# A change to a kernel

A Trainium2 kernel in Tile. Each change is traced through the code before it is run; then its result is given, and at the end why.

## The inputs

From the reference program:

~~~python
D_MODEL = 1024
BATCH = 1
SEQ = 1024
DEPTH = 2
N_MIXERS = 2
N_A = (DEPTH + 1) // 2
N_B = DEPTH // 2
N_META = 16
EXPAND = 2
E_CONV = EXPAND * D_MODEL
CONV_WIDTH = 3
E_MLSTM = EXPAND * D_MODEL
N_HEADS = 4
DV = E_MLSTM // N_HEADS
DK = DV // 2
QK = N_HEADS * DK
CHUNK = 64
RMS_EPS = 1e-6
kernel_name = "hybrid_shortconv_mlstm_interleaved"
_drawn_inputs = setup_inputs
def setup_inputs(seed: int = 0) -> dict:
    key = jax.random.key(seed)
    ks = jax.random.split(key, 12)
    f32 = jnp.float32
    x = jax.random.normal(ks[0], (BATCH, SEQ, D_MODEL), f32)
    meta_tokens = jax.random.normal(ks[1], (N_META, D_MODEL), f32)
    norm_w = 1.0 + 0.05 * jax.random.normal(ks[2], (DEPTH, D_MODEL), f32)
    conv_in_w = jax.random.normal(ks[3], (N_A, D_MODEL, 4 * E_CONV), f32) * D_MODEL ** -0.5
    conv_w = jax.random.normal(ks[4], (N_A, CONV_WIDTH, E_CONV), f32) * CONV_WIDTH ** -0.5
    conv_out_w = jax.random.normal(ks[5], (N_A, E_CONV, D_MODEL), f32) * E_CONV ** -0.5
    n_in = 2 * QK + 3 * E_MLSTM + 2 * N_HEADS
    mlstm_in_w = jax.random.normal(ks[6], (N_B, D_MODEL, n_in), f32) * D_MODEL ** -0.5
    i_bias = 0.1 * jax.random.normal(ks[7], (N_B, N_HEADS), f32)
    f_bias = jnp.linspace(3.0, 6.0, N_HEADS, dtype=f32)[None, :] + 0.1 * jax.random.normal(ks[8], (N_B, N_HEADS), f32)
    mlstm_gate_b = jnp.concatenate([i_bias, f_bias], axis=-1)
    mlstm_head_norm_w = 1.0 + 0.05 * jax.random.normal(ks[9], (N_B, E_MLSTM), f32)
    mlstm_out_w = jax.random.normal(ks[10], (N_B, E_MLSTM, D_MODEL), f32) * E_MLSTM ** -0.5
    final_norm_w = 1.0 + 0.05 * jax.random.normal(ks[11], (D_MODEL,), f32)
    return {"x": x, "meta_tokens": meta_tokens, "norm_w": norm_w, "conv_in_w": conv_in_w,
            "conv_w": conv_w, "conv_out_w": conv_out_w, "mlstm_in_w": mlstm_in_w,
            "mlstm_gate_b": mlstm_gate_b, "mlstm_head_norm_w": mlstm_head_norm_w,
            "mlstm_out_w": mlstm_out_w, "final_norm_w": final_norm_w}
def setup_inputs(seed=0):
    import zlib
    import numpy as np
    out = dict(_drawn_inputs(seed))
    spreads = {}
    factors = {'mlstm_head_norm_w': 4.128}
    for name, (base, spread) in spreads.items():
        noise = np.random.default_rng([zlib.crc32(name.encode()), seed]).standard_normal(out[name].shape)
        drawn = base * np.exp(spread * noise) if base else spread * noise
        out[name] = __import__('jax').numpy.asarray(drawn.astype(out[name].dtype))
    for name, factor in factors.items():
        out[name] = (out[name] * factor).astype(out[name].dtype)
    return out
~~~

## The kernel

This version passes the check below. Parts that the changes do not touch are left out, as marked.

~~~python
from contextlib import ExitStack
from copy import copy
from functools import partial
import concourse.bass as bass
import concourse.tile as tile
from concourse import bass_isa, mybir
from concourse._compat import with_exitstack
F32 = mybir.dt.float32
F16 = mybir.dt.float16
I32 = mybir.dt.int32
AF = mybir.ActivationFunctionType
ALU = mybir.AluOpType
AX = mybir.AxisListType
PSUM = bass.MemoryType.PSUM
DRAM = bass.MemoryType.DRAM
P = 128
# ... lines 17 to 25 left out
DV = 512
NC = 4
CHUNK = SEQ // NC
EPS = 1e-6
HALF = 512
RISE = 18
SPLIT0 = ((slice(0, 264), slice(264, 528)), (slice(528, 784), slice(784, 1040)))
SPLIT1 = tuple(tuple(slice(NMETA + p * 512 + i * 256, NMETA + p * 512 + (i + 1) * 256) for i in range(2)) for p in range(2))
WT = 12
UT = 7
QKV_SCALE = 2.0 ** -16
TINY = 2.0 ** -100
OPS = ("P1", "P2", "P6", "P5", "P7", "P3", "P4")
PASSES = ((0, 0), (0, 1), (1, 0))
def pair(t, *idx):
    return tuple(x[idx] for x in t)
@with_exitstack
def trunk(ctx, tc, hx, wci, wco, wqk, wv, woz, wg, wmo, cw, nw, gb, hnw, fnw, out):
    nc = tc.nc
    const = ctx.enter_context(tc.tile_pool(name="const", bufs=1))
    small = ctx.enter_context(tc.tile_pool(name="small", bufs=4))
    wraw = ctx.enter_context(tc.tile_pool(name="wraw", bufs=3))
    wsum = ctx.enter_context(tc.tile_pool(name="wsum", bufs=2))
    whl = ctx.enter_context(tc.tile_pool(name="whl", bufs=5))
    big = ctx.enter_context(tc.tile_pool(name="big", bufs=1))
    bounce = ctx.enter_context(tc.tile_pool(name="bounce", bufs=4, space=DRAM))
    spreading = {}
    class Largest:
        def __init__(self, mx, name, k=1, by_dram=False):
            if mx.shape[1] > k:
                m1 = small.tile([P, 2], F32, tag="m1", name=f"m0_{name}")[:, :k]
                nc.vector.tensor_reduce(out=m1, in_=mx.rearrange("p (k n) -> p k n", k=k), axis=AX.X, op=ALU.max)
                mx = m1
            self.name, self.all = name, []
            for i in range(k):
                if "psum" in spreading and not by_dram:
                    t = spreading["psum"](f"all_{name}_{i}")[:, :P]
                    nc.tensor.matmul(t, mx[:, i : i + 1].broadcast_to([P, P]), ident, start=True, stop=True)
                else:
                    row = bounce.tile([1, P], F32, tag="row", name=f"row_{name}_{i}")
                    nc.sync.dma_start(row.rearrange("o (p n) -> (o p) n", n=1), mx[:, i : i + 1])
                    t = spreading["pool"].tile([P, P], F32, tag="all", name=f"all_{name}_{i}")
                    nc.sync.dma_start(t, row.partition_broadcast(P))
                self.all.append(t)
        def get(self):
            m1 = small.tile([P, 2], F32, tag="m1", name=f"m1_{self.name}")[:, : len(self.all)]
            for i, t in enumerate(self.all):
                nc.vector.tensor_reduce(out=m1[:, i : i + 1], in_=t, axis=AX.X, op=ALU.max)
            return m1
    def exponent(mx, name):
        m1 = (mx if isinstance(mx, Largest) else Largest(mx, name)).get()
        nc.vector.tensor_scalar(out=m1, in0=m1, scalar1=TINY, scalar2=None, op0=ALU.max)
        e = small.tile([P, 1], I32, tag="e", name=f"e_{name}")
        nc.vector.tensor_scalar(out=e, in0=m1.bitcast(I32), scalar1=0x7F800000, scalar2=None, op0=ALU.bitwise_and)
        return e
    def block_scale(mx, t, name):
        e = exponent(mx, name)
        s = small.tile([P, 1], F32, tag="s", name=f"s_{name}", bufs=8)
        inv = small.tile([P, 1], F32, tag="inv", name=f"inv_{name}", bufs=8)
        nc.vector.tensor_scalar(out=s.bitcast(I32), in0=e, scalar1=-1.0, scalar2=float((254 + t) << 23), op0=ALU.mult, op1=ALU.add)
        nc.vector.tensor_scalar(out=inv.bitcast(I32), in0=e, scalar1=float(t << 23), scalar2=None, op0=ALU.subtract)
        return s, inv
    def times(a, b, name, tag="ds"):
        t = small.tile([P, 1], F32, tag=tag, name=name, bufs=8)
        nc.vector.tensor_scalar(out=t, in0=a, scalar1=b, scalar2=None, op0=ALU.mult)
        return t
    def absmax(out_, in_, axis=AX.X):
        nc.vector.tensor_reduce(out=out_, in_=in_, axis=axis, op=ALU.max, apply_absolute_value=True)
    def split(dst, raw, s, eng=None, only=("hi", "lo")):
        hi, lo = dst
        if "hi" in only:
            if s is None:
                nc.scalar.copy(hi, raw)
            else:
                nc.scalar.activation(hi, raw, AF.Identity, scale=s)
        if "lo" in only:
            if s is None:
                (eng or nc.vector).tensor_tensor(out=lo, in0=raw, in1=hi, op=ALU.subtract)
            else:
                nc.vector.scalar_tensor_tensor(out=lo, in0=raw, scalar=s, in1=hi, op0=ALU.mult, op1=ALU.subtract)
    class Unit:
# ... lines 107 to 117 stand in the diff
        def load(self, which=(0, 1)):
            self.r = self.r or [None, None]
            for i in which:
# ... lines 121 to 131 stand in the diff
            if len(self.seen) == self.mx.shape[1]:
                if self.by_call:
                    self.m0 = small.tile([P, 1], F32, tag="m0", name=f"m0_{self.name}", bufs=2)
                    nc.vector.tensor_reduce(out=self.m0, in_=self.mx, axis=AX.X, op=ALU.max)
                else:
                    self.top = Largest(self.mx, self.name, by_dram=self.raws is not None)
        def spread(self):
            self.top = Largest(self.m0, self.name)
        def largest_in(self, *quarters):
            if self.mx is None:
                self.mx = small.tile([P, 4], F32, tag="mx4", name=f"mx_{self.name}", bufs=1)
            for i in quarters:
                absmax(self.mx[:, i : i + 1], self.r[i // 2][:, i % 2, :])
            self.found(quarters)
        def scales(self):
            self.s, self.inv = block_scale(self.top, WT, self.name)
            if self.layer is not None:
                self.ds = times(self.inv, inv_u[self.layer], f"ds_{self.name}")
        def sum(self, i):
            (a11, a12), (a21, a22) = ([r[:, x, :] for x in range(2)] for r in self.r)
            if i % 2 == 0:
                self.sums.append(wsum.tile([P, 2, 512], F32, tag="sum", name=f"s{i}_{self.name}"))
            t = self.sums[i // 2]
            s1, s2 = self.sums[0][:, 1, :], self.sums[0][:, 0, :]
            o, a, b, op = ((s1, a21, a22, ALU.add), (s2, s1, a11, ALU.subtract), (t[:, 0, :], a11, a21, ALU.subtract), (t[:, 1, :], a12, s2, ALU.subtract))[i]
            nc.gpsimd.tensor_tensor(out=o, in0=a, in1=b, op=op)
        def operands(self, step, *only):
            only = only or ("hi", "lo")
            if step == "a":
                self.put(self.r[0], ("P1", "P2"), step, only)
            elif step == "b":
                self.put(self.sums[0], ("P6", "P5"), step, only)
            elif step == "c":
                self.put(self.sums[1], ("P7", "P3"), step, only)
            elif self.a21:
                self.put(self.r[1], ("A21", "P4"), step, only)
            else:
                self.put(self.r[1][:, 1:2, :], ("P4",), step, only)
        def stages(self):
            if self.plain:
                if self.r is None:
                    self.load()
                yield
                if self.mx is None:
                    self.largest()
                yield
                self.scales()
                yield
                for step in "ad":
                    if step not in self.rooms:
                        self.operands(step)
                    yield
                return
# ... lines 185 to 191 stand in the diff
                    self.sum(i)
            yield
            for step in "abcd":
                self.operands(step)
                yield
    class GateUnit:
        def __init__(self, src, name):
            self.src, self.name, self.left = src, name, 2
        def stages(self):
            raw = wraw.tile([P, 2, 512], F32, tag="raw", name=f"raw_{self.name}")[:, 0, :]
            nc.sync.dma_start(raw, self.src)
            mx = small.tile([P, 2], F32, tag="mx", name=f"mx_{self.name}")[:, 0:1]
            absmax(mx, raw)
            top = Largest(mx, self.name)
            yield
            self.s, self.inv = block_scale(top, WT, self.name)
            self.w = whl.tile([P, 2, 512], F16, tag="whi", name=f"whl_{self.name}").rearrange("p a (k c) -> p (a k) c", c=128)
            split((self.w[:, :, 0:64], self.w[:, :, 64:128]), raw.rearrange("p (k c) -> p k c", c=64), self.s)
            yield
    units = {}
    order = []
    def announce(key, unit, by_steps=True):
        units[key] = unit
        if by_steps:
            order.append(unit)
        else:
            unit.left = 0
    def all_stages():
        for u in order:
            for _ in u.stages():
                u.left -= 1
                yield
    prep = all_stages()
    def step():
        next(prep, None)
    def ready(key):
        u = units[key]
        while u.left:
            step()
        return u
    def take(key):
        ready(key)
        return units.pop(key)
    class Operands:
        def __init__(self, groups, spare=None, s=None, t1=0):
            self.first = t1
            self.q = [list(q) + [None] for q, _ in groups]
            for q, t in zip(self.q, spare or [q[3] for q in self.q]):
                q[4] = t
            self.dst = [d for _, d in groups]
            self.s = s
        def hi(self, x, i, gs=None):
            for g in gs or range(len(self.q)):
                o, q = self.dst[g][x][0], self.q[g][i]
                if self.s is None:
                    nc.scalar.copy(o, q)
                else:
                    nc.scalar.activation(o, q, AF.Identity, scale=self.s)
        def lo(self, x, i, gs=None, eng=None):
            for g in gs or range(len(self.q)):
                (o_hi, o), q = self.dst[g][x], self.q[g][i]
                if self.s is None:
                    (eng or nc.vector).tensor_tensor(out=o, in0=q, in1=o_hi, op=ALU.subtract)
                else:
                    nc.vector.scalar_tensor_tensor(out=o, in0=q, scalar=self.s, in1=o_hi, op0=ALU.mult, op1=ALU.subtract)
        def put(self, x, i):
            for g in range(len(self.q)):
                self.hi(x, i, (g,))
                self.lo(x, i, (g,))
        def sub(self, o, a, b, eng, gs=None):
            for g in gs or range(len(self.q)):
                q = self.q[g]
                (eng or nc.vector).tensor_tensor(out=q[o], in0=q[a], in1=q[b], op=ALU.subtract)
        def t1(self, eng=None, gs=None):
            self.sub(self.first, 1, 0, eng, gs)
        def t2(self, eng=None):
            self.sub(4, 3, self.first, eng)
        def t3(self, eng=None):
            self.sub(1, 3, 1, eng)
        def t4(self, eng=None):
# ... lines 272 to 301 left out
    for j in range(NJ):
        announce(f"xc{j}", Unit(wci[2 * j], f"xc{j}", a21=j == 0, layer=0, plain=j == 0))
        announce(f"zb{j}", Unit(wci[2 * j + 1], f"zb{j}", a21=j == 0, layer=0, plain=j == 0))
        G = j // 4 - 1
        if j % 4 == 0 and j > 0 and G < 2 or j == NJ - 1:
            for g in (2, 3) if j == NJ - 1 else (G,):
                for i in range(2):
                    announce(f"co{g}_{i}", Unit(wco[g, i], f"co{g}_{i}"), (g, i) != (NG - 1, 1))
    for hd in range(NH + 1):
        if hd == 0:
            announce("g", GateUnit(wg, "g"))
        if hd < NH:
            for which in (1, 0) if hd == 0 else (0, 1):
                announce(f"{'qk'[which]}{hd}", Unit(wqk[which, hd], f"{'qk'[which]}{hd}", which == 1), hd > 0)
# ... lines 316 to 318 left out
        if hd < NH:
            for i in range(2):
                announce(f"v{hd}_{i}", Unit(wv[hd, i], f"v{hd}_{i}", True), hd > 0 or i > 0)
            for which in range(2):
                for i in range(2):
                    announce(f"{'oz'[which]}{hd}_{i}", Unit(woz[which, hd, i], f"{'oz'[which]}{hd}_{i}", layer=1))
# ... lines 325 to 334 left out
    ident16 = const.tile([P, P], F16, name="ident16")
# ... lines 336 to 342 left out
    spreading["pool"] = l0.enter_context(tc.tile_pool(name="largest", bufs=3, side="right", reuse_waits="tile"))
    nws, inv_u, s_u = [], [], []
    with tc.tile_pool(name="rise", bufs=1, space=PSUM) as p:
        spreading["psum"] = lambda name: p.tile([P, 512], F32, name=name)
        rise = p.tile([P, P], F32, name="rise")
        for _ in range(RISE // 2):
            nc.tensor.matmul(rise, ones, ones, start=True, stop=True)
        for i in range(2):
            mx = small.tile([P, 1], F32, tag="mx", name=f"mx_nw{i}")
            absmax(mx, nw_sb[:, i, :])
            s, inv = block_scale(mx, UT, f"nw{i}")
# ... lines 354 to 362 left out
        for _ in range(RISE - RISE // 2):
            nc.tensor.matmul(rise, ones, ones, start=True, stop=True)
        del spreading["psum"]
    class Rstd:
        def __init__(self, tmp, acc, n, blocks, name, sums=None):
            self.tmp, self.acc, self.n, self.blocks, self.name = tmp, acc, n, blocks, name
            self.sums = acc[:, 1024 - blocks :] if sums is None else sums[:, :blocks]
            self.opened, self.r, self.banks = False, None, set()
        def add(self, term, blocks, last):
            for i, b in enumerate(blocks):
                mm(self.sums[: self.n, b : b + 1], term[:, i * self.n : (i + 1) * self.n], ones[:, :1], not self.opened, last)
                self.opened = True
        def root(self, blocks=None):
# ... lines 376 to 379 left out
            nc.scalar.activation(r, self.sums[: self.n, b], AF.Sqrt, scale=1.0 / D, bias=eps[: self.n])
# ... lines 381 to 391 left out
        def beside(self, acc):
            other = copy(self)
            other.acc, other.banks = acc, set()
# ... lines 395 to 400 left out
    class Normed:
        def __init__(self, pool, i, cols, name, spare=None):
            self.i, self.cols = i, cols
            n = cols[0].stop - cols[0].start
            self.rooms = tiles = [pool.tile([P, 2, 2, 2, n], F32, name=f"u32_{name}_{r}") for r in range(2)]
# ... lines 406 to 421 left out
    class Squares:
        def __init__(self, pool, w, name):
            self.pool, self.w, self.name = pool, w, name
            self.room = pool.tile([P, 2, 2, w], F32, name=f"ssq_{name}")
            self.sums, self.terms = [None, None], [[], []]
            self.quarters, self.squares = [], []
        def square(self):
            nh, hv = self.quarters.pop(0)
            if self.sums[nh] is not None:
                sq = self.pool.tile([P, 2, self.w], F32, tag="sq", name=f"sq_{self.name}", bufs=3)
                self.squares.append((nh, sq))
            else:
                self.sums[nh] = sq = self.room[:, nh]
                self.terms[nh].append(sq)
            nc.scalar.activation(sq, hv, AF.Square)
        def add(self, eng):
            nh, sq = self.squares.pop(0)
            o = self.sums[nh]
            eng.tensor_tensor(out=o, in0=o, in1=sq, op=ALU.add)
# ... lines 441 to 445 left out
    def pool(stack, name, **kw):
        return stack.enter_context(tc.tile_pool(name=name, reuse_waits="tile", **{"bufs": 1, **kw}))
# ... lines 448 to 452 left out
    with l0:
# ... lines 454 to 468 left out
        uo0 = [[tuple(p.tile([P, 2, TH], F16, name=f"u0_{r}_{x}_{i}") for x in ("hi", "lo")) for i in range(len(OPS))] for r, p in enumerate((kept_pool, ub_b))]
# ... lines 470 to 480 left out
        with ExitStack() as n0:
            nt = pool(n0, "nt0")
            b12 = tuple(nt.tile([P, 4, TH], F16, name=f"b12_{x}") for x in ("hi", "lo"))
# ... lines 484 to 504 left out
            def product(acc, a, b, fresh):
                feed(
                    spans(acc), lambda kt: pair(unit.ops[a], slice(None), slice(kt * P, (kt + 1) * P)),
                    lambda kt, c: pair(u.dst[kt // 2][b], slice(None), kt % 2, c), 4, fresh,
                )
            with by_hand(mybir.EngineType.PE):
# ... lines 511 to 522 left out
                zb, following = units["zb0"], units["xc1"]
                zb.by_call = following.by_call = True
                zb.load((0,))
# ... lines 526 to 553 left out
                zb.load((1,))
# ... lines 555 to 569 left out
                zb.largest((0,))
# ... lines 571 to 576 left out
                zb.largest((1,))
# ... lines 578 to 585 left out
                zb.spread()
# ... lines 587 to 615 left out
                following.largest((0,))
# ... lines 617 to 620 left out
                following.largest((1,))
# ... lines 622 to 643 left out
        gt = tuple(tmp.tile([P, 7, 2, TH], F16, name=f"g_{x}") for x in ("hi", "lo"))
        def project(name, on11, on12, on21, on22):
            unit = take(name)
            ops = unit.ops
# ... lines 648 to 650 left out
            def run(x, acc, fresh):
                i = OPS.index(x)
                feed(spans(acc), lambda kt: pair(ops[x], slice(None), slice(kt * P, (kt + 1) * P)), lambda kt, c: pair(uo0[kt // 2][i], slice(None), kt % 2, c), 4, fresh)
# ... lines 654 to 676 left out
        def conv_tile(j, g, between):
            xt = row_tile("xz", f"x_{j}")
            c2 = []
            project(
                f"xc{j}",
# ... lines 682 to 690 left out
            if j == NJ - 1:
                for un in range(2):
                    units[f"co3_{un}"].largest()
# ... lines 694 to 706 left out
            project(
                f"zb{j}",
# ... lines 709 to 713 left out
        class Lane:
            def __init__(self, ops, new, pieces, quarter):
                self.ops, self.new, self.pieces, self.quarter = ops, new, pieces, quarter
        def add_product(name, groups, inv_g, copies, hook=None, direct_in=None, order=None):
            by_products = isinstance(inv_g, dict)
            taken = {}
            for un, gi in order or [(un, gi) for un in range(2) for gi in range(len(groups))]:
                lanes = groups[gi]
                if un not in taken:
                    unit = units.pop(f"{name}_{un}") if by_products else take(f"{name}_{un}")
                    taken[un] = unit.ops, None if by_products else times(unit.inv, inv_g, f"ds_{name}_{un}")
# ... lines 725 to 727 left out
                ops, ds = taken[un]
                if by_products:
                    ds = inv_g[un, gi]
                def run(op, lanes, accs, fresh):
                    for lane, acc in zip(lanes, accs):
                        for pieces in lane.pieces(acc):
                            for n in range(6):
                                (q, kt), passes = ((n // 2, n % 2), ((0, 0), (1, 0), (0, 1))) if by_products else ((n % 3, n // 3), PASSES)
                                a, b = passes[q]
                                for o, m, cols, opens in pieces:
                                    mm(
                                        o, ops[op][a][:, kt * 256 + m * P : kt * 256 + (m + 1) * P], lane.ops[op][b][:, kt, cols],
# ... lines 740 to 784 left out
        def whole_lane(ops, m):
            return Lane(
                ops, lambda name: used(acc_tile(name)),
# ... lines 788 to 790 left out
        def part_lane(ops, split):
            n = split[0].stop - split[0].start
            return Lane(
                ops, lambda name: acc_tile(name)[:, :, :n],
# ... lines 795 to 805 left out
        def conv_out(G, inv_g, hook=None):
            add_product(f"co{G}", [[whole_lane(ops_in(gt), m) for m in range(2)]], inv_g, copy_two, hook)
        def group_ops(G, g32, mxg):
            s, inv = block_scale(mxg, WT, f"g{G}")
            if G == 3:
                flat = g32.rearrange("p e a n -> p e (a n)")
                for cs, ops in zip(SPLIT0, part_ops):
                    moving_ops([([flat[:, 2 * kh : 2 * kh + 2, c] for kh in range(2) for c in cs], ops)], s, nc.gpsimd)
# ... lines 814 to 821 left out
        for j in range(NJ):
# ... lines 823 to 826 left out
            if j == NJ - 1:
                early = pool(ahead, "ahead", side="right")
                for un in range(2):
                    unit = units[f"co3_{un}"]
                    unit.raws = [early.tile([P, 2, 512], F32, name=f"early_{un}_{i}") for i in range(2)]
# ... lines 832 to 838 left out
            absmax(m_new[:, jj : jj + 1], g_new[:, jj].rearrange("p a n -> p (a n)"))
# ... lines 840 to 856 left out
        uo = tuple(ub.tile([P, 7, 4, HALF], F16, name=f"u1_{x}") for x in ("hi", "lo"))
        um = ub.tile([P, KT, 48], F16, name="um")
# ... lines 859 to 862 left out
        free = [t for ops in uo0[0] for t in ops]
        def kept_tile(dtype=F16, n=TOK):
            t = free.pop().rearrange("p a n -> p (a n)")
            return (t.bitcast(F32) if dtype == F32 else t)[:, :n]
        kt_ = tuple([kept_tile() for _ in range(2)] for _ in range(2))
        qt = tuple([kept_tile(n=SEQ) for _ in range(2)] for _ in range(2))
# ... lines 869 to 871 left out
        def kept_at(which, mh, nh):
            t, off = {"k": (kt_, NMETA), "q": (qt, 0)}[which]
            return tuple(x[mh][:, off + nh * HALF : off + (nh + 1) * HALF] for x in t)
# ... lines 875 to 882 left out
        def plain(ops, mh, kt, sl=slice(0, P)):
            x = (("P1", "P2"), ("A21", "P4"))[mh][kt // 4]
            o = (kt % 4) * P
            return pair(ops[x], slice(None), slice(o + sl.start, o + sl.stop))
        def meta_products(ops, pm, opened=False):
            for mh in range(2):
                for kt in range(KT):
                    w = plain(ops, mh, kt)
# ... lines 891 to 893 left out
        def meta_keys(pm, name):
# ... lines 895 to 898 left out
            for mh in range(2):
                keep(tuple(x[mh][:, :NMETA] for x in kt_), k32[:, mh])
# ... lines 901 to 909 left out
        def decays(hd, room):
            dec = room[:, : SEQ - CHUNK].rearrange("p (c n) -> p c n", c=NC - 1)
            nc.sync.dma_start(room[:, : SEQ - CHUNK], i_d[hd : hd + 1, NMETA + CHUNK :].partition_broadcast(P))
            return dec
        def room(x):
            t = uo[0][:, OPS.index(x)]
            return t[:, 0:2], t[:, 2:4]
        units["co3_1"].rooms = {"a": room("P7"), "b": room("P4"), "c": room("P3"), "d": room("P6")}
# ... lines 918 to 936 left out
        u32 = Normed(nt, 1, halves, "b", [x.room.rearrange("p a b n -> p (a b n)")[:, : 2 * HALF].rearrange("p (a n) -> p a n", a=2) for x in sqs])
# ... lines 938 to 943 left out
        for unit in (k_unit, q_unit, v_unit):
            unit.by_call = True
# ... lines 946 to 948 left out
        rstds, rs, at = [None, None], [None, None], [None, None]
        def square(part):
            sqs[part].square()
        def add(part, eng):
            sqs[part].add(eng)
# ... lines 954 to 981 left out
        plan = {
            (0, 0, "P2"): [(square, 0), (k_unit.largest, (0,))],
            (0, 0, "P6"): [(table,)],
            (0, 0, "P5"): [(k_unit.largest, (1,))],
# ... lines 986 to 995 left out
            (0, 1, "P2"): [(k_unit.operands, "a"), (q_unit.load, (1,)), (square, 1), (u32.gain, 2, second), (q_unit.largest, (0,)), (k_sum, 2)],
            (0, 1, "P6"): [(rooted, 0), (k_sum, 3)],
            (0, 1, "P5"): [(spread, 0), (copied, 0), (scale, 0, 0, first), (scale, 2, 0, first, pool_)],
            (0, 1, "P7"): [(u.hi, "P1", 0, first), (scale, 0, 0, second), (scale, 2, 0, second, pool_), (q_unit.largest, (1,))],
# ... lines 1000 to 1013 left out
        with by_hand(mybir.EngineType.PE):
# ... lines 1015 to 1030 left out
            def run(which, x, i, fresh=False):
                ops = unit_of[which].ops[x]
                feed(
                    [(acc[which][:, i], slice(None))], lambda kt: pair(ops, slice(None), slice(kt * P, (kt + 1) * P)),
                    lambda kt, c: pair(u_ops[x], slice(None), kt, c), 4, fresh,
                )
            def copy_acc(which, i, t):
                nc.scalar.activation(t, acc[which][:, i], AF.Identity, scale=qkv)
            def axpy(which, i, t):
                nc.vector.scalar_tensor_tensor(out=t, in0=acc[which][:, i], scalar=qkv, in1=t, op0=ALU.mult, op1=ALU.add)
            more = rs[0][:, :HALF]
            of = {("k", 0, 0): w_tiles[0], ("q", 0, 0): w_tiles[1], ("k", 1, 1): w_tiles[2], ("q", 1, 1): more, ("k", 0, 1): w_tiles[0], ("q", 0, 1): w_tiles[1]}
            def kept(which, mh, nh):
                v = of[which, mh, nh]
                keep(kept_at(which, mh, nh), v)
                if which == "q":
                    for c, run in ((1, slice(CHUNK, HALF)),) if nh == 0 else ((2, slice(0, CHUNK)), (3, slice(CHUNK, HALF))):
                        nc.scalar.copy(qd[c][:, mh], v[:, run])
            rooms = [[cpp.tile([P, 528], F32, tag="cp", name=f"c_{x}{i}").bitcast(F16)[:, :1024].rearrange("p (a n) -> p a n", a=2) for i in range(2)] for x in "kq"]
            k_unit.rooms["c"], q_unit.rooms["c"] = rooms
# ... lines 1051 to 1098 left out
            sq_rooms = [nt.tile([P, 2, 264], F32, tag="sq", name=f"d_{i}", bufs=3).rearrange("p a n -> p (a n)").bitcast(F16) for i in range(3)]
            k_unit.rooms["d"] = [t[:, :1024].rearrange("p (a n) -> p a n", a=2) for t in sq_rooms[:2]]
            q_unit.rooms["d"] = [sq_rooms[2][:, i * 512 : (i + 1) * 512].rearrange("p (a n) -> p a n", a=1) for i in range(2)]
            v_unit.load()
            run("k", "P3", 1)
            rows = [t.rearrange("p a b c n -> p (a b c n)") for t in u32.rooms]
            left = [t[:, 3 * TOK :] for t in rows]
            rows = [t[:, i * TOK : (i + 1) * TOK] for t in rows for i in range(3)]
            gate, real = sqs[0].room.rearrange("p a b n -> p (a b n)")[: 32 + NH, :TOK], slice(NMETA, TOK)
# ... lines 1108 to 1116 left out
            nc.scalar.activation(ga, gf, AF.Abs)
            k_unit.operands("d")
            q_unit.operands("d")
            v_unit.largest()
# ... lines 1121 to 1165 left out
            meta_products(k_unit.ops, km, True)
# ... lines 1167 to 1201 left out
    def project(name, sc, on11, on12, on21, on22, fresh_tile=w_tile, tokens_out=False, extra=None, during=None):
        unit = take(name)
        ops, s = unit.ops, unit.s
# ... lines 1205 to 1207 left out
        def run(x, acc, fresh):
            if not tokens_out:
                feed([(acc, slice(None))], lambda kt: pair(ops[x], slice(None), slice(kt * P, (kt + 1) * P)), lambda kt, c: pair(u_ops[x], slice(None), kt, c), 4, fresh)
                return
            for kt in range(4):
                for q, (a, b) in enumerate(PASSES):
                    for t in range(4):
                        mm(
                            acc[:, t * P : (t + 1) * P], u_ops[x][b][:, kt, t * P : (t + 1) * P], ops[x][a][:, kt * P : (kt + 1) * P],
# ... lines 1217 to 1248 left out
        if extra:
            extra(ops)
# ... lines 1251 to 1253 left out
    v_m, kw_m, p_m = (spots[0].bitcast(F16)[:NR, i : i + n] for i, n in ((0, DV), (DV, 256), (DV + 256, CHUNK)))
    one_m = one.tile([NR, 1], F16, name="one_m")
# ... lines 1256 to 1259 left out
    ones16 = one.tile([P, 1], F16, name="ones16")
    nc.vector.memset(ones16, 1.0)
    def q_or_k(hd, which, ip=None):
        if which == 0:
            dec = decays(hd, ip.tile([P, SEQ - CHUNK], F32, name=f"dec{hd}"))
        def at(mh, nh):
            return kept_at("qk"[which], mh, nh)
        def kept(mh, nh):
            def f(v):
                keep(at(mh, nh), v)
                if which == 0:
# ... lines 1271 to 1273 left out
        def kept_acc(acc, ds):
            keep_acc(at(1, 0), acc)
            if which == 0:
                nc.vector.scalar_tensor_tensor(out=qd[1][:, 1], in0=acc[:, CHUNK:], scalar=QKV_SCALE, in1=dec[:, 0], op0=ALU.mult, op1=ALU.mult)
        def meta_k(ops):
            pm = s_tile(f"km{hd}")[:, :96]
            meta_products(ops, pm)
            meta_keys(pm, f"k32_{hd}")
        return project(
            f"{'qk'[which]}{hd}",
# ... lines 1284 to 1288 left out
            extra=meta_k if which else None,
        )
    def score_units(hd, s_q, s_k):
        mx = small.tile([P, 2, 2], F32, tag="mxqk", name=f"mxqk{hd}", bufs=1)
        for i, t in enumerate((qt, kt_)):
            for mh in range(2):
                absmax(mx[:, i, mh : mh + 1], t[0][mh])
        mq = Largest(mx.rearrange("p a b -> p (a b)"), f"qk{hd}", 2).get()
# ... lines 1297 to 1319 left out
    def values(hd, at, during):
        v = tuple(at.tile([P, 8, DV], F16, name=f"v{x}_{hd}") for x in ("hi", "lo"))
        kv = small.tile([P, 2], F32, tag="kv", name=f"kv{hd}", bufs=2)
        for un in range(2):
# ... lines 1324 to 1327 left out
            def meta_v(ops):
                pm = s_tile(f"vm{hd}_{un}")
                meta_products(ops, pm[:, :96])
                sums = pm[:, :96].rearrange("p (m n) -> p m n", m=2)
                v32 = small.tile([P, 2, NMETA], F32, tag="k32", name=f"v32_{hd}_{un}", bufs=2)
                nc.scalar.activation(v32, sums[:, :, 32:48], AF.Identity, scale=qkv)
                nc.vector.scalar_tensor_tensor(out=v32, in0=sums[:, :, 0:NMETA], scalar=qkv, in1=v32, op0=ALU.mult, op1=ALU.add)
# ... lines 1335 to 1359 left out
    class Attention:
# ... lines 1361 to 1367 left out
        def weighted_keys(self):
# ... lines 1369 to 1373 left out
            for c in range(NC - 1):
                ps = s_tile(f"kw{hd}_{c}")
                room = n32[0][:, 0] if c == 0 else n32[1][:, 1 + c]
                t = tuple(room.bitcast(F16).rearrange("p (x b n) -> p x b n", x=2, b=2)[:, x] for x in range(2))
# ... lines 1378 to 1387 left out
        def decayed_queries(self, c):
            t = tuple(self.at.tile([P, 2, CHUNK], F16, tag=f"qd{x}", name=f"qd{x}{self.hd}_{c}", bufs=2) for x in ("hi", "lo"))
            split(t, qd[c], self.c_q)
            self.qdc[c] = t
        def weights(self, c):
# ... lines 1393 to 1412 left out
            p = tuple(at.tile([P, CHUNK + P], F16, tag=f"p{x}", name=f"p{x}{hd}_{c}", bufs=3) for x in ("hi", "lo"))
# ... lines 1414 to 1425 left out
        def state(self, v, c):
# ... lines 1427 to 1444 left out
            t = tuple(at.tile([P, 2, DV], F16, tag=f"st{x}", name=f"st{x}{hd}_{c}", bufs=2) for x in ("hi", "lo"))
# ... lines 1446 to 1507 left out
        def norms(self, half, km):
# ... lines 1509 to 1524 left out
            nc.scalar.activation(den, pd, AF.Abs)
# ... lines 1526 to 1533 left out
    class Gates:
        def __init__(self, hd, zt, mxh):
            self.hd, self.zt, self.mxh = hd, zt, mxh
        def apply(self, which, un, mh, nh, t, eng=None):
            et = 2 * un + mh
            nv = n32[nh][:, et, :]
            if which == 0:
# ... lines 1541 to 1546 left out
        def magnitude(self, et, nh):
            absmax(self.mxh[:, 4 * nh + et : 4 * nh + et + 1], n32[nh][:, et, :])
        def run(self, which, un, during=None):
            name = f"{'oz'[which]}{self.hd}_{un}"
            fn = AF.Silu if which else AF.Sigmoid
            def done(mh, nh):
                def f(t):
                    nc.scalar.activation(t, t, fn)
                    self.apply(which, un, mh, nh, t)
                return f
            def done_acc(acc, ds):
                t = self.zt(f"f_{name}")
                nc.scalar.activation(t, acc, fn, scale=ds)
                self.apply(which, un, 1, 0, t)
# ... lines 1561 to 1568 left out
    def whole_lane(ops, m):
        return Lane(
            ops, acc_tile, lambda acc: [[(acc, m, slice(None), True)]],
            lambda un, mh, nh: h[:, mh * 4 + un * 2 + m, halves[nh]],
        )
    def part_lane(ops, split):
        return Lane(
            ops, lambda name: acc_tile(name).rearrange("p (a n) -> p a n", a=2),
# ... lines 1577 to 1579 left out
    def last_products(gates, zp, gp):
# ... lines 1581 to 1583 left out
        def room(x, i):
            t = uo[i][:, oi[x]]
            return t[:, 0:2], t[:, 2:4]
        def rooms32(x, i):
            return [r.bitcast(F32) for r in room(x, i)]
        unit = take(f"z{hd}_1")
        ops, ds = unit.ops, unit.ds
        units[f"mo{hd}_0"].rooms = {"b": room("P1", 0), "c": room("P1", 1), "d": room("P5", 0)}
        step()
        def run(x, acc, fresh):
            feed([(acc, slice(None))], lambda kt: pair(ops[x], slice(None), slice(kt * P, (kt + 1) * P)), lambda kt, c: pair(u_ops[x], slice(None), kt, c), 4, fresh)
# ... lines 1595 to 1602 left out
        gt1 = gp.tile([P, 2, 7, 2, n], F16, name="mg_last")
        gt0 = uo[1][:, 2:6].rearrange("p a b c -> p (a b c)")[:, : 2 * 7 * 2 * n].rearrange("p (x o k c) -> p x o k c", x=2, o=7, k=2)
        gs = {}
        for part, g, (spare, first) in ((1, gt1, rooms32("P6", 0)), (0, gt0, rooms32("P3", 0))):
            ops_g = {x: tuple(g[:, y, i] for y in range(2)) for i, x in enumerate(OPS)}
# ... lines 1608 to 1610 left out
        sums = {}
# ... lines 1612 to 1617 left out
        def square(part, quarter, by_ones=False):
            nh, hv = quarter
            fresh = (part, nh) not in sums
            if fresh:
                sums[part, nh] = places.pop(0)
            sq = sums[part, nh] if fresh else squares.pop(0)
# ... lines 1624 to 1626 left out
            elif not fresh:
                adds[part].append((sums[part, nh], sq))
        def add(part, eng):
            to, sq = adds[part].pop(0)
            eng.tensor_tensor(out=to, in0=to, in1=sq, op=ALU.add)
            squares.append(sq)
        def total(part, nh, term=None):
            term = sums[part, nh] if term is None else term
# ... lines 1635 to 1652 left out
        with by_hand(mybir.EngineType.PE):
# ... lines 1654 to 1709 left out
            def finish1():
                for nh in range(2):
                    total(1, nh, sums[1, nh])
# ... lines 1713 to 1792 left out
    for hd in range(NH):
# ... lines 1794 to 1815 left out
        with ExitStack() as st:
            gp = pool(st, f"gp{hd}")
            gt = tuple(gp.tile([P, 7, 2, HALF], F16, name=f"mg{x}_{hd}") for x in ("hi", "lo"))
# ... lines 1819 to 1825 left out
def _layout(x, meta_tokens, norm_w, conv_in_w, conv_w, conv_out_w, mlstm_in_w, mlstm_gate_b, mlstm_head_norm_w, mlstm_out_w, final_norm_w):
# ... lines 1827 to 1852 left out
    zb = np.zeros((28,), f32)
    gb = np.concatenate([b[:4], zb, b[4:], zb]).reshape(64, 1)
# ... lines 1855 to 1858 left out
def kernel(**inputs):
# ... lines 1860 to 1865 left out
    for name in _INS:
        a = np.ascontiguousarray(laid[name])
        arrays[f"in_{name}_dram"] = a
        args.append(nc.dram_tensor(f"in_{name}_dram", a.shape, mybir.dt.from_np(a.dtype), kind="ExternalInput").ap())
# ... lines 1870 to 1875 left out
~~~

## The check

Each version is built for the chip and then run in the instruction-level simulator with its race detector on. The run must end, and the outputs must be finite and agree with the reference within bounds. A version can fail by a data race, a semaphore race, a deadlock, NaN or inf, wrong values, a read of memory that it has not written, or a refusal by the build. The simulator fills memory that was never written with NaN and refuses most reads of bytes that still belong to an earlier tile. Tile gives a tile its slot at its first write; tiles of one tag take their slots in the order in which the code first writes them, while other ready work may be reordered; a deadlock over slots is found when the kernel is built. The race detector takes semaphore waits and drains, with what follows from them, as order. Queue order serves between TensorE's matmuls and transposes, except in the row-tile case below; on another engine it does not order a compute instruction's write after an earlier compute instruction's read, whatever the distance. It also counts as data races, when nothing orders them, two engines on one PSUM bank and 32-partition quadrant, reads included; two matmuls from different row tiles of one tiling mode into one bank and quadrant; and two Pool instructions in which different Q7 cores both read or both write the same 16 partitions, the cores being counted from each operand's start partition. A wait on an engine's compute instruction covers its earlier compute instructions. Most reads of SBUF or PSUM bytes last written under another tensor's name are refused, padding included.

## Change 1, to the kernel above

~~~diff
--- before.py
+++ after.py
@@ -107,11 +107,13 @@
         def __init__(self, src, name, a21=False, layer=None, plain=False):
             self.src, self.name, self.a21, self.layer, self.plain, self.left = src, name, a21, layer, plain, 5
             self.ops, self.r, self.mx, self.rooms, self.sums, self.raws, self.seen, self.by_call = {}, None, None, {}, [], None, set(), False
+        def room(self, tag):
+            if tag not in self.rooms:
+                self.rooms[tag] = tuple(whl.tile([P, 2, 512], F16, tag=x, name=f"{x}{tag}_{self.name}") for x in ("whi", "wlo"))
+            return self.rooms[tag]
         def put(self, raw, names, tag, only=("hi", "lo")):
             n = raw.shape[1]
-            if tag not in self.rooms:
-                self.rooms[tag] = tuple(whl.tile([P, 2, 512], F16, tag=x, name=f"{x}{tag}_{self.name}") for x in ("whi", "wlo"))
-            t = self.rooms[tag]
+            t = self.room(tag)
             split(pair(t, slice(None), slice(0, n)), raw, self.s, only=only)
             for i, x in enumerate(names):
                 self.ops[x] = pair(t, slice(None), i)
@@ -121,11 +123,15 @@
                 r = self.raws[i] if self.raws else wraw.tile([P, 2, 512], F32, tag="raw", name=f"r{i}_{self.name}")
                 nc.sync.dma_start(r, self.src[:, 2 * i : 2 * i + 2])
                 self.r[i] = r
-        def largest(self, which=(0, 1)):
+        def largest(self, which=(0, 1), by_sum=False):
             if self.mx is None:
                 self.mx = small.tile([P, 2], F32, tag="mx", name=f"mx_{self.name}")
             for i in which:
-                absmax(self.mx[:, i : i + 1], self.r[i].rearrange("p a b -> p (a b)"))
+                r = self.r[i].rearrange("p a b -> p (a b)")
+                if by_sum:
+                    nc.scalar.activation(self.room("a")[0].rearrange("p a b -> p (a b)"), r, AF.Abs, accum_out=self.mx[:, i : i + 1])
+                else:
+                    absmax(self.mx[:, i : i + 1], r)
             self.found(which)
         def found(self, which):
             self.seen |= set(which)
@@ -185,7 +191,7 @@
             if self.r is None:
                 self.load()
             if self.mx is None:
-                self.largest()
+                self.largest(by_sum=self.name[:2] not in ("xc", "zb", "co"))
             self.scales()
             if not self.sums:
                 for i in range(4):
~~~

### Trace

1. The diff, hunk by hunk.
 - Hunk 1: the lookup of `self.rooms[tag]` moves from `put` into `room(tag)`. It touches pool `whl` (bufs=5), tags `whi` and `wlo`, `[P, 2, 512]` F16.
 - Hunk 2: `largest` gains `by_sum`. The ScalarE activation reads `r` (`[P, 1024]` F32), writes the hi half of room "a" (`[P, 1024]` F16), and writes `self.mx[:, i : i + 1]` through `accum_out`.
 - Hunk 3: the non-plain branch of `stages` passes `by_sum` True unless the name begins with `xc`, `zb` or `co`.

2. Which units take the new path? `stages` calls it only where `self.mx is None`.
 - The `plain` branch still calls `self.largest()` with the default.
 - `k_unit.largest, (0,)`, `q_unit.largest, (0,)` and `v_unit.largest()` also use the default, so head 0's k and q and first v unit keep the true maximum.
 - `co3_1`, whose "a" room is `room("P7")` in `uo`, is excluded by name, so no scratch write lands there.

3. Is the activation legal? ScalarE reads F32 from SBUF and writes F16 to SBUF, which has no 4-byte rule (that rule is for PSUM). Input and output are both 1024 elements per partition, since `rearrange("p a b -> p (a b)")` merges contiguous dims. `accum_out` is `[P, 1]` F32. The Trainium skill's activation-table page says the accumulator output adds the fp32 results along the free dim. The sum is therefore formed from fp32 results, not the rounded F16 scratch, and its destination is F32, not low precision. `Abs` is already used in `nc.scalar.activation(den, pd, AF.Abs)`, and the skill lists abs among the filler functions in every set. Legal.

4. Is every byte of `mx` written before it is read? For i=0 column 0 is written and for i=1 column 1. `found` makes `seen` = {0, 1}, whose length equals `mx.shape[1]` = 2, and then `Largest(self.mx, ...)` reduces both columns on VectorE. Both writes are under the name that is read, and Tile orders ScalarE before VectorE. Closed.

5. Can the scratch harm the operand? `room("a")` stores the pair, so `put` at step "a" reuses the same hi tile. Calls i=0 and i=1 both overwrite it, then `split` overwrites all 1024 columns: `self.r[0]` has n=2, so the slice covers the full room. The `lo` subtraction reads hi after that write. Nothing reads the scratch. Consecutive writes come from ScalarE to one tile, and Tile tracks WAW. The low tile receives its slot only at its own first write. Closed.

6. Does the early slot produce a cycle? `whi` has 5 slots, and an ordinary unit takes a, b, c, d. Take consecutive units n-1, n and n+1 with allocations 1-4, 5-8 and 9. Allocation 9 was n+1's step "a"; now it occurs in n+1's first stage and needs slot 4, the d of n-1. `all_stages` is sequential, so this follows n's d. The old order already required slot 3, n-1's c, for n's d (allocation 8). One extra release is needed, that of n-1's last products. Those products do not depend on n+1, whose scale is first used in its own operands. `take(n)` likewise ends only after n's five stages. PE work for n+1 placed by hand ahead of n-1's products could close a cycle. `del spreading["psum"]` sends a later `Largest` by DRAM unless an unseen line restores it. Many `step()` placements are in omitted lines; the printed ones show no cycle.

7. What about `units[f"mo{hd}_0"].rooms = {"b": ..., "c": ..., "d": ...}`, which replaces the dict? If stage one had already run, room "a" would be forgotten and `put` would make another `whi` tile. The first would have only completed scratch writes and would be released. With z's four tiles live, the fifth slot serves both in turn. If stage one has not run, "a" is allocated in the following `step()`. Neither case loses data.

8. What happens to the numbers? Sum ≥ max, so no fp16 overflow follows. For a normal weight, 1024 absolute values sum to about 0.8·1024 = 820σ, and the largest partition gives about 870σ. `s` maps that into [2^12, 2^13), so scaled σ is about 4.7 to 9.4, where the maximum gave about 800 to 1600. Hi at 6 leaves lo of at most 2^-9; fp16's absolute floor is about 2^-25, relative 2^-27 to σ. The weights lose almost nothing. `inv` is formed from the same exponent, so `ds` follows the scale exactly.

9. Is there a constant that does not follow? `QKV_SCALE = 2.0 ** -16` is fixed. With u scaled to about 40σ, acc is about 6·40·32 = 7680, and 7680·2^-16 ≈ 0.12. Before, it was roughly 20. Keys and queries kept as hi/lo F16 at 0.12 have lo near 2^-15, mostly subnormal, with error about 2^-25. That is about 2^-22 of the value, comparable to the two-fp16 format's own limit. Flushing of subnormals would lose this, but nothing printed shows flushing.

10. Could head 0's two v halves clash? v0_0 uses the maximum and v0_1 the sum, a ratio near 2^7 to 2^8. `kv` is `[P, 2]`, one column per unit, and units already had separate `s`. The state scaling is in omitted lines. A shared scale would still leave the smaller half well above fp16's floor when the larger is near 2^12.

11. Weighing: legality, initialization and scratch reuse close on printed lines. The riskiest access is the early write of `self.room("a")[0]`, closed by sequential `all_stages` and reuse through `self.rooms`. Residual risks are reduced q/k/v range through the fixed constant, then a slot cycle in unseen step placement. The forecast is a pass.

Verdict before the run: it passes the check (chance of passing: 69 in 100).

### Result

The version passed the check.

## Why change 1 passed

A near version deadlocked:

~~~text
DeadlockException: Deadlock detected!
Tile r1_co2_1_8982 (needed by I-8983, InstDMACopy from kernel.py::124) is waiting for a slot of tag 'raw' of pool 'wraw' (bufs=3); all of that tag's slots are held by r0_co2_0_8748, r0_co2_1_8980, r1_co2_0_8750.
Tile whia_co3_1_8733 (needed by I-8735, InstActivation from kernel.py::131) is waiting for a slot of tag 'whi' of pool 'whl' (bufs=5); all of that tag's slots are held by whia_co3_0_8722, whia_zb15_8499, whib_zb15_8579, whic_zb15_8635, whid_zb15_8692.
If the tiles on a line above must be live at the same time, raise bufs= for their tag or give some of them another tag.
[cut]
~~~

From that version to this one:

~~~diff
--- before.py
+++ after.py
@@ -107,5 +107,5 @@
         def __init__(self, src, name, a21=False, layer=None, plain=False):
             self.src, self.name, self.a21, self.layer, self.plain, self.left = src, name, a21, layer, plain, 5
-            self.ops, self.r, self.mx, self.rooms, self.sums, self.raws, self.seen, self.by_call, self.made = {}, None, None, {}, [], None, set(), False, set()
+            self.ops, self.r, self.mx, self.rooms, self.sums, self.raws, self.seen, self.by_call = {}, None, None, {}, [], None, set(), False
         def room(self, tag):
             if tag not in self.rooms:
@@ -124,10 +124,13 @@
                 nc.sync.dma_start(r, self.src[:, 2 * i : 2 * i + 2])
                 self.r[i] = r
-        def largest(self, which=(0, 1)):
+        def largest(self, which=(0, 1), by_sum=False):
             if self.mx is None:
                 self.mx = small.tile([P, 2], F32, tag="mx", name=f"mx_{self.name}")
             for i in which:
                 r = self.r[i].rearrange("p a b -> p (a b)")
-                nc.scalar.activation(self.room("a")[0].rearrange("p a b -> p (a b)"), r, AF.Abs, accum_out=self.mx[:, i : i + 1])
+                if by_sum:
+                    nc.scalar.activation(self.room("a")[0].rearrange("p a b -> p (a b)"), r, AF.Abs, accum_out=self.mx[:, i : i + 1])
+                else:
+                    absmax(self.mx[:, i : i + 1], r)
             self.found(which)
         def found(self, which):
@@ -160,5 +163,4 @@
             nc.gpsimd.tensor_tensor(out=o, in0=a, in1=b, op=op)
         def operands(self, step, *only):
-            self.made.add(step)
             only = only or ("hi", "lo")
             if step == "a":
@@ -183,5 +185,5 @@
                 yield
                 for step in "ad":
-                    if step not in self.made:
+                    if step not in self.rooms:
                         self.operands(step)
                     yield
@@ -190,5 +192,5 @@
                 self.load()
             if self.mx is None:
-                self.largest()
+                self.largest(by_sum=self.name[:2] not in ("xc", "zb", "co"))
             self.scales()
             if not self.sums:
~~~

The easiest break is a `whi` slot opened too early and held too long. Scratch from `self.room("a")[0]` is the unit's real room "a", kept until its operands are multiplied (unless `rooms` is replaced, as co3_1's is later), and `whl` has five slots.

The near version took this path in every `largest()`. In `conv_tile` at `j == NJ - 1`, `units[f"co3_{un}"].largest()` stands after zb15's operands and before its `project`. The message shows `whi` full with `whia_co3_0_8722` and zb15's a, b, c and d, while `whia_co3_1_8733`, needed by activation I-8735, waits. Likely work which zb15's products need waits behind that blocked activation, so those slots never free. co2's raws fill `wraw` for the same reason, likely.

Here `largest(self, which=(0, 1), by_sum=False)` keeps that explicit call, and those of the by-hand plans, on `absmax`, which needs no `whl` tile. The only `by_sum` call, in `stages`, leaves out `xc`, `zb` and `co`. The units that do take `by_sum` open "a" in their own first stage, one unit at a time. The deciding rule, that a tile takes its slot at first write and waits if all are held, comes from the check's terms and the message. The near version's deadlock is found at build, so nothing reaches a chip.

The trace in hindsight. The forecast was right. Steps 2 and 6 decided it.

Step 2 is false where co3_1 "is excluded by name": its explicit `largest()` takes the default `by_sum=False` and sets `mx`, so the filter in `stages` is not what protects it. At that call `room("P7")` was not yet assigned either.

Step 9 has no printed support for "about 40σ", which is likely false: `block_scale(mx, UT, f"nw{i}")` scales by norm weights, whose maximum lies in [1, 2), giving 2^7 = 128. With that, 6·128·32 = 24576, and times 2^-16 is 0.375, not 0.12. How the scale reaches u is left out.

Steps 6, 7, 9 and 10 rested on left-out lines; the pass settles their slot doubts at the build and their range doubts in the simulator.

To carry over. When scratch is put in a unit's own operand room, find every early explicit call, not only the staged one, and count how many slots of that tag are still held by earlier units at that first write.
